# A change to a kernel

A Trainium2 kernel in raw Bass. Each change is traced through the code before it is run; then its result is given, and at the end why.

## The inputs

From the reference program:

~~~python
D_MODEL = 1024
BATCH = 1
SEQ = 512
DEPTH = 2
N_MIXERS = 2
CONV_CHANNELS = D_MODEL
CONV_WIDTH = 31
HEAD_DIM = 64
HEADS_PER_GROUP = 4
DILATION_PAIRS = ((128, 1), (512, 4), (2048, 16))
N_GROUPS = len(DILATION_PAIRS)
N_HEADS = N_GROUPS * HEADS_PER_GROUP
D_ATTN = N_HEADS * HEAD_DIM
N_BUCKETS = 32
REL_MAX_DISTANCE = 2048
D_FF = -(-8 * D_MODEL // (3 * 256)) * 256
EPS = 1e-6
N_CONV_LAYERS = (DEPTH + 1) // 2
N_ATTN_LAYERS = DEPTH // 2
NEG_INF = -1e30
DEPTH_2 = 1
RET_HEADS = 8
DSA_HEADS = 8
RET_WIDTH = RET_HEADS * HEAD_DIM
DSA_WIDTH = DSA_HEADS * HEAD_DIM
MIX_WIDTH = RET_WIDTH + DSA_WIDTH
IDX_HEADS = 8
IDX_DIM = 64
TOPK_MAX = 256
RET_CHUNK = 128
Q_BLOCK = 128
D_FF_2 = 2816
CONV_WIDTH_2 = 3
ROPE_THETA = 10000.0
IN_SIZES = (RET_WIDTH, RET_WIDTH, RET_WIDTH, RET_WIDTH,
            DSA_WIDTH, HEAD_DIM, HEAD_DIM,
            IDX_HEADS * IDX_DIM, IDX_DIM, IDX_HEADS)
_drawn_inputs = setup_inputs
def setup_inputs(seed=0):
    out = dict(first_inputs(seed))
    for name, value in second_inputs(seed + 1).items():
        if name != "x":
            out[name + "_2"] = value
    return out
def setup_inputs(seed=0):
    import zlib
    import numpy as np
    out = dict(_drawn_inputs(seed))
    spreads = {}
    factors = {'conv_b_pw1': 2.685,
     'conv_ln_b': 3.103,
     'mix_norm_post_2': 3.507,
     'ffn_norm_pre_2': 3.483,
     'ffn_norm_post_2': 5.084,
     'conv_b_2': 7.058}
    for name, (base, spread) in spreads.items():
        noise = np.random.default_rng([zlib.crc32(name.encode()), seed]).standard_normal(out[name].shape)
        drawn = base * np.exp(spread * noise) if base else spread * noise
        out[name] = __import__('jax').numpy.asarray(drawn.astype(out[name].dtype))
    for name, factor in factors.items():
        out[name] = (out[name] * factor).astype(out[name].dtype)
    return out
~~~

## The kernel

This version passes the check below. Parts that the changes do not touch are left out, as marked.

~~~python
import concourse.bass as bass
from concourse import mybir
from concourse.alu_op_type import AluOpType as ALU
from contextlib import ExitStack
F32 = mybir.dt.float32
F32R = mybir.dt.float32r
ACT = mybir.ActivationFunctionType
AX = mybir.AxisListType
P = 128
SEQ = 512
D_MODEL = 1024
DT = D_MODEL // P
CONV_WIDTH = 31
FF_TILES = 22
FF_HALF = FF_TILES // 2
EPS = 1e-6
COLS = 256
UNIT_K = FF_HALF
FIRST_COLS = DT // 2 * COLS
LAYERS = [("pw1", 8, 8), ("pw2", 4, 8),
          ("gu0a", 11, 8), ("dn0a", 4, 11), ("gu0b", 11, 8), ("dn0b", 4, 11),
          ("qkv", 9, 8), ("wo", 4, 6),
# ... lines 23 to 29 stand in the diff
RET_HEADS = 8
VECS = [("norm_mix0", 8), ("norm_mix1", 8), ("norm_ffn0", 8), ("norm_ffn1", 8), ("final", 8),
        ("b_pw1", 16), ("w_dw", CONV_WIDTH * 8), ("b_dw", 8), ("ln_g", 8), ("ln_b", 8), ("b_pw2", 8),
        ("mix_pre", 8), ("mix_post", 8), ("ffn_pre", 8), ("ffn_post", 8), ("conv3_w", 3 * 44), ("conv3_b", 44), ("masks", 8),
        ("ret_zeta", RET_HEADS), ("ret_carry", RET_HEADS // 2)]
MIX0, FFN0, MIX1, FFN1, FINAL, MIX_POST, FFN_PRE, FFN_POST = range(8)
X_BASE = {FFN0: 0, MIX1: 8, FFN1: 16, FINAL: 24, FFN_PRE: 40}
H_BASE = {MIX0: 0, FFN0: 8, MIX1: 16, FFN1: 24, FINAL: 32, FFN_PRE: 40}
Y_BASE = {MIX_POST: 0, FFN_POST: 8}
SS_ADDS = [4, 7, 7, 7, 7, 5, 7, 5]
POOL_LAST = 2
LN_PAIR = 4
LN_SUMS = [m for m in range(DT) if m != LN_PAIR + 1]
TOKEN_NORMS = [MIX0, MIX_POST, FFN_PRE, FFN_POST]
COPIED_NORMS = [FFN_PRE, FFN_POST]
SS_BASE = [sum(SS_ADDS[:n]) for n in range(8)]
HALF_TOKENS = SEQ // 2
HD = 64
GROUP_HEADS = 4
BUCKETS = 32
NEG = -1e30
DIAG = 384
TOPK = 128
PE_TILES = [(4, 0), (6, 10)]
PE_TAPS = [(m, t) for m, t0 in PE_TILES for t in range(t0, CONV_WIDTH)]
PE_ENDS = [n + 1 for n, (m, t) in enumerate(PE_TAPS) if t == CONV_WIDTH - 1]
DVE_TILES = [(0, 8, CONV_WIDTH), (2, 0, CONV_WIDTH), (3, 0, CONV_WIDTH), (6, 0, 10), (7, 0, CONV_WIDTH)]
DVE_TAPS = [12] * 7
POOL_TILES = [(0, 8), (1, CONV_WIDTH), (5, CONV_WIDTH)]
POOL_STEPS = [(m, t) for m, end in POOL_TILES for t in range(end + (end == CONV_WIDTH))]
POOL_ENDS = [len([x for x in POOL_STEPS if x[0] <= m]) for m, end in POOL_TILES]
SCALED = [n for n, (m, t) in enumerate(POOL_STEPS) if t >= (1 if m == 0 else 2) and t < CONV_WIDTH]
CHUNK, CHUNK_BUFS = 6, 4
CHUNKS = (len(PE_TAPS) + CHUNK - 1) // CHUNK
# ... lines 64 to 114 left out
        self.name, self.n, self.kt, self.base = name, n, kt, base
# ... lines 116 to 143 left out
def build(nc, a, out):
    layers, base = {}, 0
# ... lines 146 to 150 left out
    of_unit = [l for l in order for _ in range(l.n)]
    by_blocks = [layers[name].base + j for name in KINDS for j, kind in enumerate(KINDS[name]) if kind == "S"]
# ... lines 153 to 156 left out
    ctx = ExitStack()
    with ctx:
# ... lines 159 to 200 left out
        T_g = sb("T_g", [P, SEQ])
        T_u = sb("T_u", [P, SEQ])
# ... lines 203 to 213 left out
        E_hi = [sb(f"E_hi{k}", [P, 4, QUARTER], F32R, at=e_at[k]) for k in range(4)]
        E_lo = [sb(f"E_lo{k}", [P, 4, QUARTER], F32R, at=e_at[k] + 4096) for k in range(4)]
        EZ = [sb(f"EZ{k}", [P, 4, QUARTER], at=e_at[k] + 4096) for k in range(4)]
# ... lines 217 to 255 left out
        ISC = sb("ISC", [P, 3, SEQ], at=arena + 59392)
        LEFT = sb("LEFT", [P, 3, SEQ], at=arena + 59392)
        SSUM2 = sb("SSUM2", [P, SEQ], at=arena + 61440)
        SQ2 = sb("SQ2", [P, 2, SEQ], at=arena + 63488)
        WK = sb("WK", [P, SEQ], at=arena + 65536)
        AV = sb("AV", [P, 4, HD], at=arena + 67584)
        LEFT0 = sb("LEFT0", [P, P], at=arena + 68608)
        IW = sb("IW", [P, 4, 8], at=arena + 69632)
        TOP8 = sb("TOP8", [P, 8], at=arena + 69760)
        NEGMAX = sb("NEGMAX", [P, 2, 2], at=arena + 69824)
        DEN = sb("DEN", [P, 2, 2], at=arena + 69856)
        RDEN = sb("RDEN", [P, 2, 2], at=arena + 69888)
        A2 = [sb(f"A2{i}", [P, SEQ], at=tail(i)) for i in range(2)]
        RF = sb("RF", [P, SEQ], at=tail(4))
        XI = sb("XI", [P, RET_HEADS // 2, P], at=xi_at)
        KT = sb("KT", [P, 3, P], at=xi_at + 2048)
        STATE = sb("STATE", [P, 3, HD], at=tail(0) + 2048)
        QX = [sb(f"QX{i}", [P, 3, P], at=tail(5) + 1536 * i) for i in range(2)]
        TS = [sb(f"TS{i}", [P, SEQ], at=tail(2 + i)) for i in range(2)]
        TAP = [SQ[:, 0, :], SQ[:, 1, :], STD[:], T_hid[:], T_u[:], R[:]]
        TAP += [sb(f"TAP{i}", [P, SEQ], at=arena + 32256 + 2048 * i)[:] for i in range(5)]
        CV2 = sb("CV2", [P, SEQ], at=arena + 32256 + 2048 * 5)
        GATE = [T_act, T_g]
        ZERO = sb("ZERO", [P, SEQ], at=arena + 26112)
        UP_hi = sb("UP_hi", [P, 2, PADDED], F32R, at=arena + 17408)
        UP_lo = sb("UP_lo", [P, 2, PADDED], F32R, at=arena + 21760)
        D_hi = [sb(f"D_hi{i}", [P, CHUNK, P], F32R, at=tail(i)) for i in range(3)]
        D_hi.append(sb("D_hi3", [P, CHUNK, P], F32R, at=arena + 26112))
        D_lo = [sb(f"D_lo{i}", [P, CHUNK, P], F32R, at=tail(3 + i)) for i in range(3)]
        D_lo.append(sb("D_lo3", [P, CHUNK, P], F32R, at=arena + 26112 + 3072))
        tap_hi = sb("tap_hi", [P, CONV_WIDTH * DT], F32R, at=arena + 68352)
        tap_lo = sb("tap_lo", [P, CONV_WIDTH * DT], F32R, at=arena + 69344)
        T4 = [T_g, T_u, T_act, T_hid]
        LN_SQ = [SQ[:, 0, :], SQ[:, 1, :], T_u[:], T_act[:]]
# ... lines 290 to 296 stand in the diff
            if isinstance(j, At):
                return vecs[:, bass.ds(j.v(1, o), 1)]
            return vecs[:, o + j:o + j + 1]
        ident, ones, headsum, later = (cmat[:, i, :] for i in range(4))
        def behind(L, u):
            return int(u.parity != L.base % 2)
        def raw_block(b, s, n):
            return W_raw[b][:, 0:DT * COLS].rearrange("p (k s n c) -> p k s n c", s=2, n=2, c=P)[:, :, s, n, :]
        def raw_front(b):
            return W_raw[b][:, 0:DT * COLS].rearrange("p (k s n c) -> p s k n c", s=2, n=2, c=P)[:, :, :, 0, :]
        def front(w):
            return w[:, 0:2 * BLOCK].rearrange("p (s k c) -> p s k c", s=2, c=P)
# ... lines 309 to 316 stand in the diff
            return raw_in[u % 2], 16 * (u // 2) + 16
        def row_stat(kind, t, i, blk, n):
            h = 2 * (t % 2) + i
            if t < 2:
                return ST[:, 0, kind, :].rearrange("p (b h) -> p b h", h=4)[:, blk:blk + n, h:h + 1].rearrange("p b o -> p (b o)")
            return MD[:, t // 2 - 1, blk:blk + n, 4 * kind + h:4 * kind + h + 1].rearrange("p b o -> p (b o)")
        def part(q):
            return slice(q * HALF_TOKENS, (q + 1) * HALF_TOKENS)
        def tokens(ap, blk):
            return ap[:, blk * P:(blk + 1) * P]
        DILATION = (1, 4, 16)
        def permuted(ap, g):
            return ap.rearrange("p (r i) -> p i r", r=DILATION[g]) if g else ap
        def by_step(ap, g):
            return ap.rearrange("p (i r) -> p i r", r=DILATION[g]) if g else ap
        def unpermuted(ap, g):
            if g == 0:
                return ap
            if g == 1:
                return ap.rearrange("p (i b) -> p b i", b=4)
            return ap.rearrange("p (i r) -> p r i", r=16)
        def blocked(ap, g):
            if g == 0:
                return ap
            return ap.rearrange("p (b i) -> p b i", b=4 if g == 1 else 16)
        JOBS = dilated_jobs()
        def sem(name):
            return ctx.enter_context(nc.semaphore(name))
        x_in = [sem(f"x_in{i}") for i in range(4)]
        vec_in = sem("vec_in")
        const2_in = sem("const2_in")
        const_in = sem("const_in")
        eps_set = sem("eps_set")
        raw_in = [sem(f"raw_in{b}") for b in range(2)]
# ... lines 351 to 356 left out
        acc_free = sem("acc_free")
        glu_made = acc_free
# ... lines 359 to 385 left out
        xc_sq = sem("xc_sq")
# ... lines 387 to 393 left out
        x_half = sem("x_half")
# ... lines 395 to 485 left out
        u_lo = sem("u_lo")
        diag_made = sem("diag_made")
        conv_pe = sem("conv_pe")
# ... lines 489 to 496 left out
        gate_summed, SUMMED0 = xc_made, DT + 1
# ... lines 498 to 506 left out
        block = ctx.enter_context(nc.Block())
        gu_base = {f"gu{l}{h}": 22 * l + 11 * k for l in range(3) for k, h in enumerate("ab")}
        @block.sync
        def _(sp):
            def load(L, src, j):
                u = j.plus(L.base)
                b = u.parity
                if u.i is not None or u.c >= 2:
                    if u.i is None and u.c - 2 in by_blocks:
                        sp.wait_ge(slot_lo, SLOT0 + 3 * by_blocks.index(u.c - 2) + 3)
# ... lines 517 to 520 left out
            def swap_kv():
                for i, dst in enumerate((KK, II)):
                    sp.wait_ge(raw_made, i + 1)
                    for lo in (0, HD):
                        sp.dma_start(dst[lo:lo + HD, :], A2[i][0:HD, :]).then_inc(kv_in[i], 16)
                        for q in range(2):
                            sp.dma_start(TSK[lo + 32 * q:lo + 32 * q + 32, i, :],
# ... lines 528 to 549 left out
            for k, L in enumerate(order):
# ... lines 551 to 579 left out
                if L.name in KINDS:
# ... lines 581 to 594 left out
        def _(pe):
# ... lines 596 to 625 left out
            def unit(L, j, x_hi, x_lo, ready=None, between=None, beside_second=None):
                u = j.plus(L.base)
                pe.wait_ge(w_lo, u.v(1, 1))
                if u.i is not None or u.c >= 2:
                    pe.wait_ge(acc_free, u.v(1, -1))
# ... lines 631 to 680 left out
            def last_unit(L):
                u = L.base + L.n - 1
                pe.wait_ge(w_lo, u + 1)
                pe.wait_ge(acc_free, u - 1)
                for q in range(2):
                    if q:
                        pe.wait_ge(acc_free, u)
# ... lines 688 to 717 left out
            def bias_products():
# ... lines 719 to 721 left out
                pe.wait_ge(acc_free, layers["pw2"].base)
# ... lines 723 to 759 left out
            for j in range(1, L.n):
                pe.wait_ge(w_lo, j + 1)
                if j >= 2:
                    pe.wait_ge(acc_free, j - 1)
# ... lines 764 to 772 left out
            pe.wait_ge(acc_free, L.n)
# ... lines 774 to 794 left out
            def three_units(L):
                pe.wait_ge(w_lo, L.base + 2)
                pe.wait_ge(acc_free, L.base)
# ... lines 798 to 827 left out
            def block_product(L, b, i, k, first, last):
                dst = quarters(L, b)[(0, 1, 2, 0, 1, 0, 3)[i]]
# ... lines 830 to 837 left out
                else:
                    m, half = 2 * k + (i in (2, 4)), i == 4
                    cols = slice(QUARTER * half, QUARTER * half + QUARTER)
# ... lines 841 to 845 left out
            def block_unit(L, j, l):
                u = L.base + j
                b, s = u % 2, by_blocks.index(u)
                pe.wait_ge(w_lo, u + 1)
                pe.wait_ge(acc_free, u - 1)
# ... lines 851 to 866 left out
            def mixed(l, name, norm=None):
                L = layers[name]
                for j in range(L.n):
                    if kind(L, j) == "S":
# ... lines 871 to 875 left out
            def feed_forward(l, norm):
                if f"gu{l}a" in KINDS:
# ... lines 878 to 905 left out
            def dilated_scores(n):
# ... lines 907 to 910 left out
                for blk, c, w, keys in blks:
                    for i in range(2):
                        lo = HD * i
                        k = VQK[lo:lo + HD, 12 + t, :]
                        k = k[:, P * keys[0]:P * (keys[-1] + 1)] if t < 2 else tokens(k, blk)
                        last = nc.tensor.matmul(S_BANK[i][:, c:c + w], tokens(VQK[lo:lo + HD, 6 + t, :], blk), k,
# ... lines 917 to 931 left out
            def dilated_values(n):
# ... lines 933 to 938 left out
                for x, (blk, c, key) in enumerate(ch):
                    first = x == 0 or ch[x - 1][0] != blk
                    end = x + 1 == len(ch) or ch[x + 1][0] != blk
                    for i in range(2):
                        lo = HD * i
                        last = nc.tensor.matmul(PV_BANK[lo:lo + HD, blk * P:(blk + 1) * P], VT[:, t, key, lo:lo + HD],
# ... lines 945 to 981 left out
            for j in range(1, L.n):
                u = L.base + j
                pe.wait_ge(w_lo, u + 1)
                if j == 1:
                    pe.wait_ge(acc_free, u - 1)
# ... lines 987 to 1021 left out
            def index_scores(p):
# ... lines 1023 to 1029 left out
                for i in range(2):
                    lo, w = HD * i, P * (b + 1)
                    nc.tensor.matmul(AUX[(2 * p + i) % 4][:, 0:w], IQ[lo:lo + HD, t, b * P:(b + 1) * P],
                                     II[lo:lo + HD, 0:w], start=True, stop=True).then_inc(idx_ps, 1)
# ... lines 1034 to 1080 left out
            def ret_states(t):
                pe.wait_ge(ret_taken, RET_STEPS * t + 2)
                pe.wait_ge(rv_tok, 2 if t < 2 else 4)
                for b in range(3):
                    for i in range(2):
                        lo, c = HD * i, HD * (2 * t + i)
                        last = nc.tensor.matmul(RS_BANK[1][lo:lo + HD, HD * b:HD * (b + 1)], KT[:, b, lo:lo + HD],
                                                RVT[:, b, c:c + HD], start=True, stop=True)
                last.then_inc(ret_ps, 1)
            def ret_scores(t):
                pe.wait_ge(rope_made, (11, 12, 15, 16)[t])
                pe.wait_ge(ret_taken, RET_STEPS * t + 5)
                for b in range(4):
                    for i in range(2):
                        lo = HD * i
                        last = nc.tensor.matmul(tokens(RS_BANK[i], b), RQK[lo:lo + HD, 4 + t, P * b:P * (b + 1)],
                                                RQK[lo:lo + HD, t, P * b:P * (b + 1)], start=True, stop=True)
                        if b == 3:
                            last.then_inc(ret_ps, 1)
            def ret_values(t):
# ... lines 1101 to 1103 left out
                for b in range(4):
                    for i in range(2):
                        lo, c = HD * i, HD * (2 * t + i)
                        nc.tensor.matmul(RO_BANK[lo:lo + HD, P * b:P * (b + 1)], RVT[:, b, c:c + HD], tokens(A2[i], b),
                                         start=(b == 0), stop=False)
                pe.wait_ge(qx_made, t + 1)
                for b in range(1, 4):
                    for i in range(2):
                        lo = HD * i
                        last = nc.tensor.matmul(RO_BANK[lo:lo + HD, P * b:P * (b + 1)], STATE[lo:lo + HD, b - 1, :],
                                                QX[t % 2][lo:lo + HD, b - 1, :], start=False, stop=(b == 3))
# ... lines 1115 to 1165 left out
            for j in range(1, L.n):
                u = L.base + j
                pe.wait_ge(w_lo, u + 1)
                if j == 1:
                    pe.wait_ge(acc_free, u - 1)
# ... lines 1171 to 1174 left out
                        pe.wait_ge(inp_taken, 2 * (j - 1) + half + 1)
                    if (j, half) == (12, 1):
                        pe.wait_ge(a_e, 32)
                    for k in range(L.kt):
                        last = product(u % 2, L, half, k, H_hi, H_lo, INP_BANKS[j][half])
                        if k == L.kt - 1:
                            last.then_inc(acc_ready, 1)
                        beside(SLOTS * j + 8 * half + k)
            L = layers["wout"]
            pe.wait_ge(w_lo, L.base + 1)
            pe.wait_ge(inp_taken, 25)
            for k in (4, 5, 6, 7, 0, 1, 2, 3):
                if k < 4:
                    pe.wait_ge(m_lo_made, k + 1)
                else:
                    pe.wait_ge(a_lo_made, k - 3)
                for half in range(2):
                    last = product(L.base % 2, L, half, k, H_hi, H_lo, first=4, last=3)
                    if k == 3:
                        last.then_inc(acc_ready, 1)
            steps(pe, L.n, lambda j: None if j.i is None and j.c == 0 else unit(L, j, H_hi, H_lo), first=1)
            u = L.base + L.n - 1
            pe.wait_ge(acc_free, u)
            idle_products(PS[2 * ((u + 1) % 2)], 1)
            token_sum(MIX_POST)
            pe.wait_ge(r_made, MIX_POST + 1)
            token_spread(AUX[1], r_ps)
            idle_products(PS[2 * ((u + 1) % 2)], 3)
            feed_forward(2, FFN_PRE)
            last_unit(layers["dn2b"])
            last_sum(1)
            last_spread(1)
        def split_hi(act, L, j):
# ... lines 1208 to 1213 stand in the diff
            n = min(L.kt, DT) * COLS
            act.wait_ge(raw_in[b], u.half(16, 16))
            if u.i is not None or u.c >= 2:
                act.wait_ge(acc_ready, u.v(2, -2))
            i = nc.scalar.activation(W_hi[b][:, 0:n], W_raw[b][:, 0:n], ACT.Copy)
            if L.kt > DT:
                i = nc.scalar.activation(W_hi_tail[behind(L, u)][:], W_raw[b][:, n:n + TAIL], ACT.Copy)
            i.then_inc(w_hi, 1)
        def front_of(act, u):
            act.wait_ge(*raw_of(u))
            act.wait_ge(acc_ready, 2 * u - 2)
            nc.scalar.activation(front(W_hi[u % 2]), raw_front(u % 2), ACT.Copy).then_inc(front_hi, 1)
        def front_sums(act, u):
            b = u % 2
            act.wait_ge(sums_made, SUMS0 + 4 * by_blocks.index(u) + 2)
            nc.scalar.activation(W_hi[b][:, 2 * BLOCK:4 * BLOCK], W_sum[b][:, 2 * BLOCK:4 * BLOCK], ACT.Copy).then_inc(w_hi, 1)
        def slots_of(act, u):
            s, L = by_blocks.index(u), of_unit[u]
            act.wait_ge(acc_ready, max(2 * L.base, 2 * by_blocks[s - 1] + 2 if s else 0))
            for i in range(2):
                act.wait_ge(sums_made, SUMS0 + 4 * s + 3 + i)
                nc.scalar.activation(SLOT_hi[i][:], (SUM4[L.base % 2], SUM3)[i][:], ACT.Copy).then_inc(slot_hi, 1)
            nc.scalar.activation(blocked4(SLOT_hi[2][:]), raw_block(u % 2, 1, 1), ACT.Copy).then_inc(slot_hi, 1)
        @block.scalar
        def _(act):
            act.dma_start(X[:, 2:4, :], a["x"][:, 2:4, :]).then_inc(x_in[1], 16)
            act.dma_start(cmat[:, 0:2, :], a["cmat"][:, 0:2, :]).then_inc(const_in, 16)
            act.dma_start(X[:, 6:8, :], a["x"][:, 6:8, :]).then_inc(x_in[3], 16)
            act.wait_ge(eps_set, 2)
            warms = [0]
            def warm_table(function):
                if warms[0]:
                    act.wait_ge(warmed, warms[0])
# ... lines 1247 to 1295 left out
            for m in range(DT):
# ... lines 1297 to 1301 left out
                if m == 5:
                    hi_of(act, At(1), of_unit[1])
# ... lines 1304 to 1414 left out
            def last_hi(part):
                u = At(layers["wout"].base + layers["wout"].n + 1)
                n = of_unit[u.c].kt * COLS // 2
# ... lines 1418 to 1420 left out
                cols = slice(part * n, part * n + n)
# ... lines 1422 to 1441 left out
                        h_hi(norm, gain, At(m))
                        square(norm, At(m))
                    if j:
                        pair(j - 1, l)
                    even(norm, gain, j, l)
            def mixed_steps(name, l, norm=None):
                L, q0 = layers[name], gu_base[name]
                def silu(j):
                    act.wait_ge(gate_in, q0 + j + 1)
                    nc.scalar.activation(T_act[:], T_g[:], ACT.Silu).then_inc(gate_act, 1)
                def up_out(j):
                    u = L.base + j
                    act.wait_ge(acc_ready, 2 * u + 2)
                    nc.scalar.activation(T_u[:], PS[2 * (u % 2) + 1][:], ACT.Copy).then_inc(acc_free, 1)
                def weights(j, end=False):
                    if kind(L, j) == "P":
                        split_hi(act, L, At(j - 2))
                def take(j, i, dst):
                    u = L.base + j
                    s = by_blocks.index(u)
                    act.wait_ge(*((part_made, PART0 + 5 * s + (1, 2, 4)[i]) if i < 3 else (acc_ready, 2 * u + 1)))
                    nc.scalar.activation(dst, quarters(L, u % 2)[i == 1], ACT.Copy).then_inc(part_taken, 1)
                for j in range(L.n):
                    u = L.base + j
                    last, this, then = (kind(L, j + n) for n in (-1, 0, 1))
                    first = norm is not None and j == 0
                    second = norm is not None and j == 1
                    if first:
                        continue
                    if second:
                        std(norm)
                        weights(2)
                        silu(0)
# ... lines 1475 to 1481 stand in the diff
                    if this == "S":
                        act.wait_ge(gate_act, 8 + q0 + j)
                        take(j, 0, T_g[:, 0:QUARTER])
                    if j:
                        hid_hi(At(j - 1), q0)
                    if this == "S":
                        take(j, 1, T_u[:, QUARTER:SEQ])
                    if then == "S":
                        front_sums(act, u + 1)
                    elif j and not second:
                        weights(j + 1)
                    if this == "S":
                        take(j, 2, T_g[:, QUARTER:SEQ])
                        take(j, 3, T_u[:, 0:QUARTER])
                    silu(j)
                    if this == "P" and then == "S":
                        slots_of(act, u + 1)
                up_out(L.n - 1)
                weights(L.n + 1)
                hid_hi(At(L.n - 1), q0)
            pair_steps("pw2", FFN0, "norm_ffn0", 0)
            mixed_steps("gu0a", 0, FFN0)
            add_steps("dn0a")
            mixed_steps("gu0b", 0)
            add_steps("dn0b", MIX1, "norm_mix1")
            L = layers["qkv"]
            def load_bias():
                act.wait_ge(scr_out, 16)
                t = bias_scratch.tensor
                def diagonals(h, rows, n):
                    return bass.AP(t, h * DIAG + rows - 1, [[12 * DIAG - 1, rows], [DIAG, GROUP_HEADS], [1, n]])
                act.dma_start(B0[:], diagonals(0, P, 2 * P)).then_inc(bias_in, 16)
                act.dma_start(B1[:], diagonals(4, P, P)).then_inc(bias_in, 16)
                act.wait_ge(pads_set, 3)
                for r in range(4):
                    act.dma_start(B2[32 * r:32 * r + 32, :, 32 * r:32 * r + 32], diagonals(8, 32, 32)).then_inc(bias_in, 16)
            def take_values(t):
                act.wait_ge(v_t, t + 1)
# ... lines 1520 to 1567 left out
            mixed_steps("gu1a", 1, FFN1)
            add_steps("dn1a")
            mixed_steps("gu1b", 1)
# ... lines 1571 to 1631 left out
            def keys_by_token(t):
# ... lines 1633 to 1636 left out
                for i in range(2):
                    lo = HD * i
                    nc.scalar.activation(KT[:, :, lo:lo + HD], PS[5][:, 0:3 * P].rearrange("p (b n) -> p b n", b=3)[:, :, lo:lo + HD],
# ... lines 1640 to 1720 left out
            def conv_gate_steps(name, j0, norm=None):
                L, q0 = layers[name], gu_base[name]
                def step(j):
# ... lines 1724 to 1731 left out
                    for i, y in enumerate((T_g, T_u)):
# ... lines 1733 to 1736 left out
                    nc.scalar.activation(T_act[:], T_g[:], ACT.Silu).then_inc(gate_act, 1)
# ... lines 1738 to 1893 left out
                                        XI[:, t:t + 1, :].to_broadcast([P, 3, P]), ALU.mult).then_inc(qx_made, 1)
            for j in ROPE_UNITS[3:]:
                rope(j)
                if INP_KINDS[j] == "rq":
                    for t in ((0, 1), (2, 3))[j == 9]:
                        queries_carried(t)
            add_squares(MIX_POST)
            for m in range(DT):
                add_square(FFN_PRE, At(m))
            nc.gpsimd.memset(GP[:, :, 0:2], 0.0).then_inc(pads_set, 1)
            add_squares(FFN_POST)
            for q in range(2):
                pool.wait_ge(r_copied, COPIED_NORMS.index(FFN_POST) + 1 + q)
                for i in range(POOL_LAST):
                    m, n = DT - POOL_LAST + i, POOL_LAST * q + i
                    pool.wait_ge(act_scaled, len(SCALED) + n + 1)
                    nc.gpsimd.tensor_tensor(Y[:, m, part(q)], Y[:, m, part(q)], R[:, part(q)], ALU.mult).then_inc(pool_tap, 1)
                    pool.wait_ge(pool_tap, len(POOL_STEPS) + n + 1)
                    nc.gpsimd.tensor_tensor(X[:, m, part(q)], X[:, m, part(q)], Y[:, m, part(q)], ALU.add).then_inc(x_pool, 1)
        @block.vector
        def _(dve):
            def h_lo(n, gain, m):
                dve.wait_ge(h_hi_made, m.v(1, H_BASE[n] + 1))
                dst = H_lo[:, bass.ds(m.v(), 1), :].rearrange("p o n -> p (o n)")
                hi = H_hi[:, bass.ds(m.v(), 1), :].rearrange("p o n -> p (o n)").bitcast(F32)
                src = X[:, bass.ds(m.v(), 1), :].rearrange("p o n -> p (o n)")
                scale = vec(gain, m) if gain is not None else FG[:, bass.ds(m.v(), 1)]
                nc.vector.scalar_tensor_tensor(out=dst, in0=src, scalar=scale, in1=hi, op0=ALU.mult,
                                               op1=ALU.subtract).then_inc(h_lo_made, 1)
            def rms(n):
                dve.wait_ge(std_made, n + 1)
                nc.vector.reciprocal(R[:], STD[:]).then_inc(r_made, 1)
                dve.wait_ge(r_made, n + 1)
            def split_lo(L, j):
# ... lines 1928 to 1933 stand in the diff
                n = min(L.kt, DT) * COLS
                dve.wait_ge(w_hi, u.v(1, 1))
                i = nc.vector.tensor_tensor(W_lo[b][:, 0:n], W_raw[b][:, 0:n], W_hi[b][:, 0:n].bitcast(F32), ALU.subtract)
                if L.kt > DT:
                    t = behind(L, u)
                    i = nc.vector.tensor_tensor(W_lo_tail[t][:], W_raw[b][:, n:n + TAIL], W_hi_tail[t][:].bitcast(F32), ALU.subtract)
                i.then_inc(w_lo, 1)
            def first_sums(u):
                b, n = u % 2, 4 * by_blocks.index(u)
                dve.wait_ge(*raw_of(u))
                dve.wait_ge(acc_ready, 2 * u - 2)
                one, two = (blocked4(W_sum[b][:, BLOCK * i:BLOCK * (i + 1)]) for i in (2, 3))
                nc.vector.tensor_tensor(one, raw_block(b, 0, 1), raw_block(b, 1, 1), ALU.add).then_inc(sums_made, 1)
                dve.wait_ge(sums_made, SUMS0 + n + 1)
                nc.vector.tensor_tensor(two, one, raw_block(b, 0, 0), ALU.subtract).then_inc(sums_made, 1)
            def other_sums(u):
                b, n = u % 2, 4 * by_blocks.index(u)
                two = blocked4(W_sum[b][:, 3 * BLOCK:4 * BLOCK])
                dve.wait_ge(sums_made, SUMS0 + n + 2)
                nc.vector.tensor_tensor(blocked4(SUM4[of_unit[u].base % 2][:]), raw_block(b, 1, 0), two, ALU.subtract).then_inc(sums_made, 1)
                nc.vector.tensor_tensor(blocked4(SUM3[:]), raw_block(b, 0, 0), raw_block(b, 0, 1), ALU.subtract).then_inc(sums_made, 1)
            def front_of(u):
                b = u % 2
                dve.wait_ge(front_hi, FRONT0 + by_blocks.index(u) + 1)
                nc.vector.tensor_tensor(front(W_lo[b]), raw_front(b), front(W_hi[b]).bitcast(F32), ALU.subtract)
            def front_sums(u):
                b = u % 2
                dve.wait_ge(w_hi, u + 1)
                dve.wait_ge(sums_made, SUMS0 + 4 * by_blocks.index(u) + 3)
                nc.vector.tensor_tensor(W_lo[b][:, 2 * BLOCK:4 * BLOCK], W_sum[b][:, 2 * BLOCK:4 * BLOCK],
                                        W_hi[b][:, 2 * BLOCK:4 * BLOCK].bitcast(F32), ALU.subtract).then_inc(w_lo, 1)
            def slots_of(u):
                b, s = u % 2, by_blocks.index(u)
                for i in range(2):
                    dve.wait_ge(slot_hi, SLOT_HI0 + 3 * s + i + 1)
                    nc.vector.tensor_tensor(SLOT_lo[i][:], (SUM4[of_unit[u].base % 2], SUM3)[i][:], SLOT_hi[i][:].bitcast(F32),
                                            ALU.subtract).then_inc(slot_lo, 1)
                dve.wait_ge(slot_hi, SLOT_HI0 + 3 * s + 3)
                nc.vector.tensor_tensor(blocked4(SLOT_lo[2][:]), raw_block(b, 1, 1), blocked4(SLOT_hi[2][:]).bitcast(F32),
                                        ALU.subtract).then_inc(slot_lo, 1)
# ... lines 1974 to 2002 left out
            lo_of(At(1), of_unit[1])
# ... lines 2004 to 2065 left out
            nc.vector.reciprocal(T_g[:], STD[:]).then_inc(ln_r, 1)
            dve.wait_ge(ln_r, 1)
            def ln_scale(m):
                nc.vector.tensor_tensor(CV[:, m, :], CV[:, m, :], T_g[:], ALU.mult).then_inc(ln_scaled, 1)
# ... lines 2070 to 2078 left out
            def add_steps(name, x0, norm=None, gain=None, bias=None):
                L = layers[name]
                def step(j):
                    u = j.plus(L.base)
                    b = u.parity
                    for half in range(2):
# ... lines 2085 to 2087 left out
                        if name in scaled:
                            n = 8 * scaled.index(name) + m.c
                            t = (T_g, T_u)[half]
# ... lines 2091 to 2098 left out
                        i.then_inc(x_ready, 1) if x0 is not None else i.then_inc(x_half, 1)
                    if x0 is not None:
                        dve.wait_ge(x_ready, j.v(2, x0 + 2))
                    else:
                        dve.wait_ge(x_half, j.v(2, (0 if name == "dn0a" else 8) + 2))
                    nc.vector.sem_inc(acc_free, 1)
# ... lines 2105 to 2109 left out
            def differences(norm, gain, p, l):
                n = 4 * (4 * l + p)
                one, two = slice(0, QUARTER), slice(QUARTER, SEQ)
                z, x, scale, e = ZB[p % 2], X[:, 2 * p + 1, :], vec(gain, 2 * p + 1), EZ[p]
                dve.wait_ge(z_made, Z0 + 4 * l + p + 1)
                nc.vector.tensor_tensor(e[:, 0, :], z[:, two], z[:, one], ALU.subtract).then_inc(diff_made, 1)
                nc.vector.scalar_tensor_tensor(out=e[:, 2, :], in0=x[:, two], scalar=scale, in1=z[:, two], op0=ALU.mult,
                                               op1=ALU.subtract).then_inc(diff_made, 1)
                dve.wait_ge(diff_made, DIFF0 + n + 1)
                nc.vector.scalar_tensor_tensor(out=e[:, 1, :], in0=x[:, two], scalar=scale, in1=e[:, 0, :], op0=ALU.mult,
                                               op1=ALU.subtract).then_inc(diff_made, 1)
                dve.wait_ge(diff_made, DIFF0 + n + 3)
                nc.vector.scalar_tensor_tensor(out=e[:, 3, :], in0=x[:, one], scalar=scale, in1=e[:, 1, :], op0=ALU.mult,
                                               op1=ALU.subtract).then_inc(diff_made, 1)
            def pair(p, l):
                dve.wait_ge(pair_hi, PAIR_HI0 + 4 * l + p + 1)
                nc.vector.tensor_tensor(E_lo[p][:], EZ[p][:], E_hi[p][:].bitcast(F32), ALU.subtract).then_inc(pair_lo, 1)
            def pair_steps(name, x0, norm, gain, l, bias=None):
                L = layers[name]
                for j in range(L.n):
                    u = L.base + j
                    if j:
                        differences(norm, gain, j - 1, l)
                    for half in range(2):
                        m = 2 * j + half
                        dve.wait_ge(acc_ready, 2 * u + half + 1)
                        x = X[:, m, :]
                        if bias is None:
                            i = nc.vector.tensor_tensor(x, x, PS[2 * (u % 2) + half][:], ALU.add)
                        else:
                            i = nc.vector.scalar_tensor_tensor(out=x, in0=PS[2 * (u % 2) + half][:], scalar=vec(bias, At(m)),
                                                               in1=x, op0=ALU.add, op1=ALU.add)
                        i.then_inc(x_ready, 1)
                    dve.wait_ge(x_ready, x0 + 2 * j + 2)
                    nc.vector.sem_inc(acc_free, 1)
                    for half in range(2):
                        h_lo(norm, gain, At(2 * j + half))
                    split_lo(L, At(j))
                    if j:
# ... lines 2149 to 2176 stand in the diff
                    nc.vector.tensor_tensor(T_hid[:], T_u[:], T_act[:], ALU.mult).then_inc(hid_made, 1)
                def hid_lo(j):
                    dve.wait_ge(hid_hi_made, q0 + j + 1)
                    nc.vector.tensor_tensor(HID_lo[:, j, :], T_hid[:], HID_hi[:, j, :].bitcast(F32),
                                            ALU.subtract).then_inc(hid_lo_made, 1)
                    dve.wait_ge(hid_lo_made, q0 + j + 1)
                def weights(j):
                    if kind(L, j) == "P":
                        split_lo(L, At(j - 2))
                for j in range(L.n):
                    u = L.base + j
                    last, this, then = (kind(L, j + n) for n in (-1, 0, 1))
                    second = norm is not None and j == 1
                    if norm is not None and j == 0:
                        continue
                    if second:
                        rms(norm)
                        gate(0)
                        differences(norm, gain, 3, l)
# ... lines 2196 to 2205 stand in the diff
                        hid_lo(j - 1)
                    if then == "S":
                        front_of(u + 1)
                        other_sums(u + 1)
                        front_sums(u + 1)
                    elif j and not second:
                        weights(j + 1)
                    if second:
                        pair(3, l)
                    gate(j)
                    if this == "P" and then == "S":
                        slots_of(u + 1)
                hid(L.n - 1)
                weights(L.n + 1)
                hid_lo(L.n - 1)
            def hidden(L, j, q0, lo=True):
                dve.wait_ge(gate_act, j.v(1, 8 + q0 + 1))
                nc.vector.tensor_tensor(T_hid[:], T_u[:], T_act[:], ALU.mult).then_inc(hid_made, 1)
                if lo:
                    split_lo(L, j)
                dve.wait_ge(hid_hi_made, j.v(1, q0 + 1))
                k = bass.ds(j.v(), 1)
                hi = HID_hi[:, k, :].rearrange("p o n -> p (o n)").bitcast(F32)
                nc.vector.tensor_tensor(HID_lo[:, k, :].rearrange("p o n -> p (o n)"), T_hid[:], hi,
                                        ALU.subtract).then_inc(hid_lo_made, 1)
                dve.wait_ge(hid_lo_made, j.v(1, q0 + 1))
            pair_steps("pw2", 0, FFN0, "norm_ffn0", 0, bias="b_pw2")
            mixed_steps("gu0a", 0, FFN0, "norm_ffn0")
            add_steps("dn0a", None)
            mixed_steps("gu0b", 0)
            add_steps("dn0b", 8, MIX1, "norm_mix1")
            L = layers["qkv"]
            def taken_qkv(j, half):
                kind, g = QKV_UNITS[j]
# ... lines 2240 to 2243 left out
                if half:
                    dve.wait_ge(qkv_made, 2 * j + 2)
                    nc.vector.sem_inc(acc_free, 1)
# ... lines 2247 to 2363 left out
            mixed_steps("gu1a", 1, FFN1, "norm_ffn1")
            add_steps("dn1a", None)
            mixed_steps("gu1b", 1)
# ... lines 2367 to 2369 left out
            def taken(j, half):
# ... lines 2371 to 2390 left out
                if half:
                    dve.wait_ge(inp_taken, 2 * j + 2)
                    nc.vector.sem_inc(acc_free, 1)
# ... lines 2394 to 2538 left out
            def y_steps(name, y0, add):
                L = layers[name]
                def step(j):
                    u = j.plus(L.base)
                    for half in range(2):
# ... lines 2544 to 2551 left out
                        i.then_inc(x_half, 1) if y0 is None else i.then_inc(y_ready, 1)
                    if y0 is None:
                        dve.wait_ge(x_half, j.v(2, 16 + 2))
                    else:
                        dve.wait_ge(y_ready, j.v(2, y0 + 2))
                    nc.vector.sem_inc(acc_free, 1)
# ... lines 2558 to 2571 left out
            def last_lo(part):
                u = At(layers["wout"].base + layers["wout"].n + 1)
                n = of_unit[u.c].kt * COLS // 2
                dve.wait_ge((w_half, w_hi)[part], (2, u.c + 1)[part])
                cols = slice(part * n, part * n + n)
# ... lines 2577 to 2602 left out
            def conv_gate_steps(name, j0, norm=None):
                L, q0 = layers[name], gu_base[name]
                q = q0 - 44
                def step(j):
# ... lines 2607 to 2621 left out
                    nc.vector.sem_inc(acc_free, 1)
                    for i, y in enumerate((T_g, T_u)):
# ... lines 2624 to 2626 left out
                    for i, y in enumerate((T_g, T_u)):
# ... lines 2628 to 2761 left out
~~~

## The check

Each version is built for the chip and then run in the instruction-level simulator with its race detector on. The run must end, and the outputs must be finite and agree with the reference within bounds. A version can fail by a data race, a semaphore race, a deadlock, NaN or inf, wrong values, a read of memory that it has not written, or a refusal by the build. The simulator fills memory that was never written with NaN and refuses most reads of bytes that still belong to an earlier tile. The race detector takes semaphore waits and drains, with what follows from them, as order. Queue order serves between TensorE's matmuls and transposes, except in the row-tile case below; on another engine it does not order a compute instruction's write after an earlier compute instruction's read, whatever the distance. It also counts as data races, when nothing orders them, two engines on one PSUM bank and 32-partition quadrant, reads included; two matmuls from different row tiles of one tiling mode into one bank and quadrant; and two Pool instructions in which different Q7 cores both read or both write the same 16 partitions, the cores being counted from each operand's start partition. A wait on an engine's compute instruction covers its earlier compute instructions. Most reads of SBUF or PSUM bytes last written under another tensor's name are refused, padding included.

## Change 1, to the kernel above

~~~diff
--- before.py
+++ after.py
@@ -23,7 +23,7 @@
           ("gu1a", 11, 8), ("dn1a", 4, 11), ("gu1b", 11, 8), ("dn1b", 4, 11),
           ("inp", 13, 8), ("wout", 4, 8),
           ("gu2a", 11, 8), ("dn2a", 4, 11), ("gu2b", 11, 8), ("dn2b", 4, 11)]
-KINDS = {"gu0a": "PPPSSSPSSSP", "gu0b": "PPSSSPSSSSP", "gu1a": "PPPSSSPSSSP", "gu1b": "PPSSSPSSSSP"}
+KINDS = {"gu0a": "PPPSSSSSSSP", "gu0b": "SSSSSSSSSSP", "gu1a": "PPPSSSSSSSP", "gu1b": "SSSSSSSSSSP"}
 QUARTER = SEQ // 2
 BLOCK = 4 * P
 PARTS = 7
@@ -290,7 +290,8 @@
         FIRST_SQ = [SSUM[:], SQ[:, 0, :], SQ[:, 1, :], T_g[:], T_u[:], T_act[:], T_hid[:], R[:]]
         bias_scratch = nc.dram_tensor("bias_scratch", (P, 12, DIAG), F32, kind="Internal").ap()
         bias_rows = nc.dram_tensor("bias_rows", (12, DIAG), F32, kind="Internal").ap()
-        PS = [ctx.enter_context(nc.psum_tensor(f"PS{i}", [P, SEQ], F32)) for i in range(8)]
+        PSUM = ctx.enter_context(nc.psum_tensor("PSUM", [P, 8, SEQ], F32))
+        PS = [PSUM[:, i, :] for i in range(8)]
         AUX = PS[4:8]
         def vec(name, j, n=1):
             o = vec_at[name]
@@ -309,8 +310,11 @@
         def blocked4(ap):
             return ap.rearrange("p (k c) -> p k c", c=P)
         def quarters(L, b):
-            a = PS[6:8] if b == L.base % 2 else (PS[5], PS[4])
-            return [x[:, 0:QUARTER] for x in (PS[2 * b], PS[2 * b + 1], a[0], a[1])]
+            x = 6 if b == L.base % 2 else 4
+            return [PSUM[:, i, 0:QUARTER] for i in (x + 1, 2 * b + 1, 2 * b, x)]
+        def two_quarters(L, b, i):
+            lo = (2 * b, 6 if b == L.base % 2 else 4)[i]
+            return PSUM[:, lo:lo + 2, 0:QUARTER]
         def kind(L, j):
             return KINDS[L.name][j] if 0 <= j < L.n else "P"
         def raw_of(u):
@@ -1208,6 +1212,11 @@
             u = j.plus(L.base + 2)
             if u.i is None and u.c >= units:
                 return
+            if u.i is None and u.c in by_blocks:
+                if u.c == of_unit[u.c].base:
+                    front_of(act, u.c)
+                    front_sums(act, u.c)
+                return
             hi_of(act, u, L if u.i is not None else of_unit[u.c])
         def hi_of(act, u, L):
             b = u.parity
@@ -1475,7 +1484,7 @@
                         pair(3, l)
                     if j and last == "P":
                         up_out(j - 1)
-                    if this == "S" and last == "S":
+                    if this == "S" and (last == "S" or j == 0):
                         slots_of(act, u)
                     if then == "S":
                         front_of(act, u + 1)
@@ -1928,6 +1937,13 @@
                 u = j.plus(L.base + 2)
                 if u.i is None and u.c >= units:
                     return
+                if u.i is None and u.c in by_blocks:
+                    if u.c == of_unit[u.c].base:
+                        first_sums(u.c)
+                        front_of(u.c)
+                        other_sums(u.c)
+                        front_sums(u.c)
+                    return
                 lo_of(u, L if u.i is not None else of_unit[u.c])
             def lo_of(u, L):
                 b = u.parity
@@ -2149,28 +2165,26 @@
                         pair(j - 1, l)
             def mixed_steps(name, l, norm=None, gain=None):
                 L, q0 = layers[name], gu_base[name]
-                one, two = slice(0, QUARTER), slice(QUARTER, SEQ)
+                def halves(t):
+                    return t[:].rearrange("p (h n) -> p h n", h=2)
                 def gate(j):
                     u = L.base + j
                     if kind(L, j) == "P":
                         dve.wait_ge(acc_ready, 2 * u + 1)
                         nc.vector.tensor_tensor(T_g[:], PS[2 * (u % 2)][:], R[:], ALU.mult).then_inc(gate_in, 1)
                         return
-                    s, q = by_blocks.index(u), quarters(L, u % 2)
+                    s = by_blocks.index(u)
                     dve.wait_ge(part_made, PART0 + 5 * s + 5)
                     dve.wait_ge(part_taken, TAKEN0 + 4 * s + 3)
-                    nc.vector.tensor_tensor(T_g[:, one], T_g[:, one], q[2], ALU.add).then_inc(gate_summed, 1)
-                    nc.vector.tensor_tensor(T_g[:, two], T_g[:, two], q[1], ALU.add).then_inc(gate_summed, 1)
-                    dve.wait_ge(gate_summed, SUMMED0 + 3 * s + 2)
+                    nc.vector.tensor_tensor(halves(T_g), halves(T_g), two_quarters(L, u % 2, 0), ALU.add).then_inc(gate_summed, 1)
+                    dve.wait_ge(gate_summed, SUMMED0 + s + 1)
                     nc.vector.tensor_tensor(T_g[:], T_g[:], R[:], ALU.mult).then_inc(gate_in, 1)
                 def up(j):
                     u = L.base + j
-                    s, q = by_blocks.index(u), quarters(L, u % 2)
+                    s = by_blocks.index(u)
                     dve.wait_ge(part_taken, TAKEN0 + 4 * s + 4)
-                    nc.vector.tensor_tensor(T_u[:, two], T_u[:, two], q[0], ALU.add).then_inc(gate_summed, 1)
                     dve.wait_ge(acc_ready, 2 * u + 2)
-                    dve.wait_ge(gate_summed, SUMMED0 + 3 * s + 3)
-                    nc.vector.tensor_tensor(T_u[:, one], T_u[:, one], q[3], ALU.add).then_inc(acc_free, 1)
+                    nc.vector.tensor_tensor(halves(T_u), halves(T_u), two_quarters(L, u % 2, 1), ALU.add).then_inc(acc_free, 1)
                 def hid(j):
                     dve.wait_ge(gate_act, 8 + q0 + j + 1)
                     dve.wait_ge(acc_free, L.base + j + 1)
@@ -2196,10 +2210,10 @@
                         weights(2)
                     if last == "S":
                         up(j - 1)
-                        if this == "S":
-                            slots_of(u)
                     if j:
                         hid(j - 1)
+                    if this == "S" and (last == "S" or j == 0):
+                        slots_of(u)
                     if then == "S":
                         first_sums(u + 1)
                     if j:
~~~

### Trace

1. The hunks in order.
 - KINDS: gu0a/gu1a become "PPPSSSSSSSP", and gu0b/gu1b become "SSSSSSSSSSP". This sets `by_blocks`, hence every index s.
 - PSUM: eight bank tensors become one `PSUM [P, 8, SEQ]`, with `PS[i]` now an access pattern `PSUM[:, i, :]`.
 - `quarters`: a new bank order. `two_quarters`: a new two-bank operand.
 - ScalarE `split_hi`: an early return for S units, with `front_of`/`front_sums` when the unit is its layer's base.
 - ScalarE `mixed_steps`: `slots_of` also at j == 0.
 - VectorE `split_lo`: the same return, with four calls.
 - VectorE `gate`/`up`: two-bank adds; `gate_summed` falls from three increments per S unit to one.
 - VectorE loop: `slots_of(u)` moves behind `hid(j-1)` and gains j == 0.

2. PSUM size and operands. 8 × 512 × 4 = 16 KiB per partition, the whole of PSUM, as before. Each `PSUM[:, i, :]` covers one 2 KiB bank. `PS[2 * (u % 2)][:]` slices an access pattern; `TAP` and `T_hid[:]` handle patterns similarly, and `AUX = PS[4:8]` is still a list. `PS[5][:, 0:3 * P].rearrange(...)` works on a pattern.

3. `quarters` against `two_quarters`. Before, with b equal to base parity: q = (PS[2b], PS[2b+1], PS6, PS7). VectorE added q[2] to T_g one, q[1] to T_g two, q[0] to T_u two and q[3] to T_u one. Now q = (x+1, 2b+1, 2b, x). `two_quarters(…,0)` is banks 2b, 2b+1: one gets 2b = q[2], two gets 2b+1 = q[1]. `two_quarters(…,1)` is x, x+1: one gets x = q[3], two gets x+1 = q[0]. The mapping agrees by index. The pattern has the shape [P, 2, 256], and `halves(T_g)` is [P, 2, 256]. There is one PSUM input and the other input is in SBUF, which is legal; the steps stay inside one partition, as dim 0 gives partitions.

4. Does PE use the same order? `quarters(L, b)[(0, 1, 2, 0, 1, 0, 3)[i]]` is index-based, so product 0 goes to q[0], and so on. ScalarE's `quarters(L, u % 2)[i == 1]` takes q[0] or q[1]. All follow the list. Bank reuse: with b other than base parity the old extras were (PS5, PS4), q[2]=PS5, q[3]=PS4; now the extras are 4 and 5 as x, x+1. The set of four banks is unchanged, but the roles move: q[0], first written and thrice taken, is now an AUX bank, and q[2] is 2b.

5. Do the roles break the PE waits? `block_unit` waits `acc_free >= u - 1`, meaning unit u-2 has been freed. Unit u-2 has the same parity, hence the same four banks, so every role is covered if both are S. For u-2 of kind P only 2b, 2b+1 were used. The AUX banks 4..7 have other users: the norm sums (`token_sum`, `AUX[1]` spread), and P–S transitions.

6. gu0b at j=0. Its units now begin at S, right after dn0a. dn0a is plain, using PS0..3 only. Bank x for base parity is 6,7, for the other 4,5. Who last used AUX before gu0b? gu0a's S units up to j=9; unit gu0a 9 frees through `up` in `acc_free`, and dn0a waits on acc_free far beyond. In gu0a, the first S unit is j=3, as before; AUX uses for the norm FFN0 precede by three units, and R was read by then. S units in gu0a have L.base-based parity, so bank choice is consistent. Closed for AUX.

7. acc_free order. `up(j)`'s single add now carries the `acc_free` increment; it reads x, x+1, and the T_g add over 2b, 2b+1 is earlier on VectorE. A wait on an engine's compute instruction covers its earlier compute instructions, so PE's wait on acc_free covers both. `hid(j)` waits `acc_free >= L.base + j + 1`, which covers the T_u write.

8. Bank collisions in `gate` and `up`. `gate` waits `part_made >= 5s+5` and `part_taken >= 4s+3`. Does PE still write 2b or 2b+1 when VectorE adds them? Before, `gate` read q[2] and q[1] under the same waits; both are still q[2] and q[1]. `up` before read q[0] after part_taken 4s+4 and q[3] after acc_ready 2u+2; now both come after acc_ready 2u+2. ScalarE's `take(j, 3)` reads q[0] at `acc_ready 2u+1`, done by part_taken 4s+4. Order holds.

9. gate_summed counts. One per S unit: SUMMED0 = DT + 1, s-th gives SUMMED0 + s + 1. The semaphore is `xc_made`, shared. Does anything else wait on its later value with a constant of three per unit? A later user such as xc_made in the conv layer could, yet SUMMED0 = DT+1 puts the mixed units after the conv. No such wait is printed.

10. T_u in `up`: before, the T_u two add came after part_taken 4s+4, the fourth take, writing T_u one. The single add covers both halves after the same wait. Good.

11. Entry to gu0b, ScalarE. `split_hi(act, L, j)` is called from `add_steps("dn0a")` with u = j + L.base + 2. dn0a has 4 units; j=2 gives u = gu0b base, j=3 gives base+1. If add_steps used a hardware loop, `u.i` would be non-None and the S test skipped. The `steps` helper peels by some unseen rule; `u.i is None and u.c >= units` shows that tails are peeled at least near an end. The call in wout, `None if j.i is None and j.c == 0`, shows static trips too. Lines deciding the loop bounds for dn0a are left out.

12. Base unit u0 = gu0b base: ScalarE runs `front_of` (waits raw, acc_ready 2u-2) and `front_sums` (waits sums_made 4s+2), VectorE `first_sums`, `front_of`, `other_sums`, `front_sums`. VectorE's first_sums needs only raw and acc_ready 2u-2; ScalarE's front_hi needs the same. No circular wait: ScalarE front_sums waits on VectorE first_sums, VectorE front_of waits on ScalarE front_of, issued earlier. At dn0a j=2, unit u0-2 gives acc_ready 2(u0-2)+2 = 2u0-2. The step has it by then.

13. Base+1, j=1 of gu0b: split skipped, as u.c != base. In mixed_steps at j=0, then == "S": ScalarE `front_of(act, u+1)`, `front_sums`; VectorE `first_sums(u+1)`, and so on. acc_ready ≥ 2(u+1)-2 = 2u: unit u-1 done, which holds from dn0a's last unit. Matches the w_hi order: u0, then u0+1.

14. `slots_of` at j=0: ScalarE waits acc_ready max(2*L.base, 2*by_blocks[s-1]+2) = 2*L.base, the end of dn0a. sums_made SUMS0 + 4s+3 and +4 come from `other_sums`, which VectorE ran at dn0a j=2. PE's unit u0 needs slot_lo. VectorE `slots_of(u)` at j=0 follows no up/hid. ScalarE: at j=0, last = kind(-1) = "P", `if j and` skips. Good; PE's own waits follow slot_lo.

15. SUM buffers: `SUM4[of_unit[u].base % 2]`, `SUM3`, W_sum. SUM4 and SUM3 sit where? Lines with their addresses are left out. The index by base parity hints that SUM4 alternates between homes. During dn0a j=2, other_sums writes SUM4/SUM3, earlier than ever before, while dn0a is still running. For gu0a, first S at j=3 was already preceded by P units of its own layer. So could SUM4, SUM3 or W_sum overlay something dn0a still uses? The tails are the obvious overlay: dn units have kt = 11, W_hi_tail/W_lo_tail and W_raw tails. `slots_of` waits 2*L.base precisely so SLOT waits out dn0a, showing the slots alias something of the previous layer, and SUM4's parity choice suggests selecting the tail not live. `behind(L, u)` is `u.parity != L.base % 2`, giving the tail buffer by position in the layer.

16. Tail liveness at dn0a j=2: units j=2 (behind 0) and j=3 (behind 1) of dn0a. VectorE writes u0's sums after acc_ready 2u0-2, so unit j=2 is finished and tail 0 is free; tail 1 is live for j=3. dn0a base and gu0b base differ by 4, the same parity. SUM4[parity] was unchanged by this diff for old S units, so the choice by base parity was not added here for the new entry; its addresses are unseen. SUM3 is single.

17. Sync `load`: the raw reload of unit u waits `slot_lo SLOT0 + 3*index+3` for u-2 in by_blocks. For u0+2 it waits for slots_of(u0), executed at j=0 on VectorE; slots_of(u0) waits only on SLOT_hi, on ScalarE after acc_ready 2*L.base. No cycle. For u-2 in by_blocks with the last S at j=9 and u being the dn0b unit j=0, likewise.

18. Moved `slots_of(u)` after `hid(j-1)` on VectorE. ScalarE order at j with last S: `slots_of(act, u)`, fronts, then `take(j,0)` after gate_act, `hid_hi(j-1)`. VectorE `hid(j-1)` waits gate_act 8+q0+j, from ScalarE `silu(j-1)`, issued in the previous trip. acc_free comes from `up` just before. No wait on slots. PE unit u waits slot_lo, only delayed. `take` waits gate_act, which is silu(j-1)'s, done. `up(j-1)` waits acc_ready 2(u-1)+2, PE unit u-1, whose slots were made in the earlier trip.

19. PE waits in unit u: block_unit waits `acc_free >= u-1`, freed by `up(j-2)` in the previous trip. VectorE slots for u follow acc_ready of u-1 on ScalarE (`2*by_blocks[s-1]+2`). Consistent.

20. "last == P, this == S" at j=3 of gu0a: slots_of runs at the end of trip j=2 by `this == "P" and then == "S"`; not repeated at j=3, since j is not 0. One set per S unit. At j=0 of gu0b, kind(-1) is "P", but only the j == 0 branch fires; dn0a's steps call none. Count holds: 3 per S unit.

21. First gate in gu0b: `take(0,0)` waits gate_act 8+q0+0, silu of gu0a's last unit; T_g's former reader is done. T_u's take(0,1): former reader hid(10) of gu0a is followed by add_steps, whose `scaled` T_g/T_u use is for some named layers. At j=0 T_u's WAR with VectorE's hid(10): ScalarE hid_hi waited on hid_made, so ordered. If dn0a is in `scaled`, VectorE writes T_g/T_u; the definition is left out, but `y_steps`/`add_steps` waits use x_half, and ScalarE's take waits part_made after PE, which waited acc_free after x_half. Closed.

22. The weights of the last P: j=9 is S, then P at j=10; `elif j` weights(10) at j=9 runs `split(At(8))` → u = base+10, P. Good. For gu0a, `weights(L.n+1)` gives base+12 = dn0a j=1, and weights(11) dn0a j=0. Also good.

23. Weighing. Every new count, bank role and wait in the printed lines closes. The riskiest new accesses are first_sums' write of W_sum and other_sums' write of SUM4/SUM3 during dn0a's last unit, whose addresses are unseen; the line `dve.wait_ge(acc_ready, 2 * u - 2)` orders them after the matmuls of dn0a's third unit. The forecast is a pass, with a data race over overlaid buffers as the main alternative.

Verdict before the run: it passes the check (chance of passing: 66 in 100).

### Result

The version failed with a data race.

~~~text
RaceCondition: Single-core race (core 0)
WRITE(T_g_81) without proper synchronization with prior op READ(T_g_81) which is DVE instruction #382, but this WRITE is only synchronized with DVE instructions through #380.
Prior Instruction I-14223 : DVE TensorTensor wait:S[u_lo]>=9 out=[dt.float32@X_49_set+3072:[[4096, 128], [1, 512]]] in=[dt.float32@X_49_set+3072:[[4096, 128], [1, 512]], dt.float32@T_g_81_set:[[512, 128], [1, 512]]] op=AluOpType.add  update:S[x_half]++1
Current Instruction I-10737 : ACT Activation wait:S[conv_pe]>=88 out=[dt.float32@T_g_81_set:[[512, 128], [1, 256]]] in=[dt.float32@PSUM_set+3584:[[4096, 128], [1, 256]], 0, 1, 0] func=ActivationFunctionType.Copy  update:S[xc_sq]++1
~~~

## Trying a fix

The prior operation is VectorE's read of `T_g` while adding to `X`. Offset 3072 is m = 6, half 0 of `dn0a`'s last unit, and its update is `x_half`. The unsynchronized write is ScalarE's `take(0, 0, ...)`: it reads PSUM offset 3584, bank 7, which is `q[0]` of `gu0b`'s base unit. The wait for 88 is 52 + 5 * 7 + 1, index 7. `KINDS` set this off by making j = 0 an S unit. ScalarE now takes straight after `dn0a`. PE's `acc_free >= u - 1` covers only `dn0a`'s third unit, and `gate_act` covers only the old activation. Step 21 closed this wrongly. A repair must order both takes after the last `T_g` and `T_u` reads. `x_half` reaches 8 after `dn0a` and 16 after `dn1a`, so one wait before the first take serves `gu0b` and `gu1b`.

~~~diff
--- before.py
+++ after.py
@@ -1491,4 +1491,6 @@
                     if this == "S":
                         act.wait_ge(gate_act, 8 + q0 + j)
+                        if j == 0:
+                            act.wait_ge(x_half, 8 * l + 8)
                         take(j, 0, T_g[:, 0:QUARTER])
                     if j:
~~~

The wait covers all eight adds of the preceding down projection, hence both temporaries. VectorE makes those increments before it needs anything from the new layer, and ScalarE's slots and fronts are issued ahead of the wait, so no cycle arises. Later `x_half` increments follow VectorE's own wait for the counted ones. The remaining risk is a hidden second fault: an unseen overlay in `gu1b`, or a left-out wait on `xc_made` that still counts three sums per unit. Chance of passing: 77 in 100.

The patched version passed the check.

The run confirms that one `x_half` wait closes the reported race and that the check finds no second fault behind it; the patched version was not run on a chip. The 52 in the sum for the wait of 88 rests on `PART0`, whose definition is left out; it equals the number of entries in `PE_TAPS`. It cures the fault and keeps the change. It gives up the overlap of the first `T_g` take with the last `T_u` add. The forecast's "before it needs anything from the new layer" is false: on the trace's reading that the left-out lines of `add_steps` call `split_lo`, `first_sums` and `front_of` for `gu0b`'s base are called in `dn0a`'s third step, and `front_of` waits for ScalarE's `front_hi`. ScalarE issues that front ahead of the new wait, so no cycle follows.

## Why change 1 failed

A PE wait for `acc_free >= u - 1` reaches units up to u-2. The message shows that ScalarE's take, which waits for `part_made`, is ordered only behind VectorE's instruction #380, short of the read at #382. The last adds of `dn0a` belong to unit u-1.

In the passing kernel `gu0b` began with P units. VectorE wrote T_g itself in `gate(0)`, after its own `x_half` wait, and ScalarE's first T_u write followed `silu(0)`, which waits `gate_in`.

A chip is exposed too (not run): the Trainium skill's architecture page says engines meet only through semaphores and calls unsynced access a real hazard.

The trace in hindsight. Step 21 went wrong. It raised the exact suspicion, then closed it with "ScalarE's take waits part_made after PE, which waited acc_free after x_half". It never compared the count. Its earlier claim that "T_g's former reader is done" is false too: the `gate_act` wait reaches only the last `silu` of `gu0a`. Step 5 had already read `acc_free >= u - 1` as meaning that unit u-2 has been freed; applied to the base of `gu0b`, that reading leaves out `dn0a` j = 3.

Step 21 also left open whether `dn0a` is scaled. The printed code points to yes: `gate` multiplies only the gate by R and `up` leaves T_u unscaled, so the down projection still needs that factor. The message settles it.

Step 6 cleared the AUX banks only, and did not ask which engine writes T_g first once `gu0b` starts with S. Step 23 ranked the overlaid buffers first among the possible races; the message names T_g instead, and the patched version passed with those buffers as the change left them. Its sentence that every new count, bank role and wait in the printed lines closes is false for this wait.

To carry over. When a layer's first unit changes to a path in which another engine writes shared temporaries, check that the waits cover the last use of those temporaries, which here lies in the previous layer's last unit; where a semaphore counts freed units, numbered from 0, a wait for `u - 1` covers only the units up to u-2.
